# A change to a kernel

A Trainium2 kernel in Tile. Each change is traced through the code before it is run; then its result is given, and at the end why.

## The inputs

From the reference program:

~~~python
D_MODEL = 2048
BATCH = 1
SEQ = 128
DEPTH = 1
DEC_BATCH = 1
DEC_SEQ = 512
PAST_LEN = 128
GRID_W = 64
MLA_HEADS = 8
QK_NOPE = 128
QK_ROPE = 64
V_HEAD = 128
Q_LORA = 512
KV_LORA = 256
MLA_WIDTH = MLA_HEADS * V_HEAD
ROPE_AXIS_FREQS = QK_ROPE // 4
ROPE_THETA = 10000.0
Q_BLOCK = 128
RWKV_HEADS = 16
RWKV_HEAD = 64
RWKV_WIDTH = RWKV_HEADS * RWKV_HEAD
DECAY_LORA = 64
ICLR_LORA = 64
GATE_LORA = 128
MIX_WIDTH = MLA_WIDTH + RWKV_WIDTH
OFF_KV = Q_LORA
OFF_KR = OFF_KV + KV_LORA
OFF_RW = OFF_KR + QK_ROPE
RW_COLS = 3 * RWKV_WIDTH + DECAY_LORA + ICLR_LORA + GATE_LORA
IN_COLS = OFF_RW + RW_COLS
D_FF = ((8 * D_MODEL + 3 * 256 - 1) // (3 * 256)) * 256
LN_EPS = 1e-5
RMS_EPS = 1e-6
GN_EPS = 64e-5
ALPHA = (2.0 * DEPTH) ** 0.25
BETA = (8.0 * DEPTH) ** -0.25
kernel_name = "hymba_mla_rwkv7_flow_step"
F32 = jnp.float32
~~~

The reference program's inputs, by name, type and shape:

~~~text
x_prompt: float32 [1, 128, 2048]
x_sample: float32 [1, 512, 2048]
cache_ckv: float32 [1, 1, 128, 256]
cache_krope: float32 [1, 1, 128, 64]
state_wkv_fwd: float32 [1, 1, 16, 64, 64]
state_wkv_bwd: float32 [1, 1, 16, 64, 64]
c: float32 [1, 2048]
c_ctx: float32 [2048]
w_mod: float32 [1, 2048, 12288]
b_mod: float32 [1, 12288]
w_in: float32 [1, 2048, 4160]
q_norm_g: float32 [1, 512]
kv_norm_g: float32 [1, 256]
w_uq: float32 [1, 512, 1536]
w_uk: float32 [1, 256, 1024]
w_uv: float32 [1, 256, 1024]
tok_shift_mu: float32 [1, 3328]
w0_fwd: float32 [1, 1024]
w_up_fwd: float32 [1, 64, 1024]
a0_fwd: float32 [1, 1024]
a_up_fwd: float32 [1, 64, 1024]
w0_bwd: float32 [1, 1024]
w_up_bwd: float32 [1, 64, 1024]
a0_bwd: float32 [1, 1024]
a_up_bwd: float32 [1, 64, 1024]
g_up: float32 [1, 128, 1024]
k_k: float32 [1, 1024]
k_a: float32 [1, 1024]
r_k: float32 [1, 1024]
gn_g: float32 [1, 1024]
gn_b: float32 [1, 1024]
w_out: float32 [1, 2048, 2048]
ln1_g: float32 [1, 2048]
ln1_b: float32 [1, 2048]
w_ffn_gate: float32 [1, 2048, 5632]
w_ffn_up: float32 [1, 2048, 5632]
w_ffn_down: float32 [1, 5632, 2048]
ln2_g: float32 [1, 2048]
ln2_b: float32 [1, 2048]
~~~

## The kernel

This version passes the check below. Parts that the changes do not touch are left out, as marked.

~~~python
import math
from contextlib import ExitStack
import concourse.bass as bass
import concourse.tile as tile
from concourse import mybir
from concourse._compat import with_exitstack
F32 = mybir.dt.float32
F32R = mybir.dt.float32r
AF = mybir.ActivationFunctionType
ALU = mybir.AluOpType
AX = mybir.AxisListType
PSUM = bass.MemoryType.PSUM
P = 128
NS = 512
NP = 128
NT = NS + NP
HN = NT // 2
NK = NT + NP
HK = NK // 2
D = 2048
KT = D // P
FF = 5632
NFF = FF // P
NPAIR = 8
C = 64
NCH = NT // C
NWIN = 33
ALPHA = 2.0 ** 0.25
LN_EPS = 1e-5
RMS_EPS = 1e-6
GN_EPS = 64e-5
EXPH = math.exp(-0.5)
VEC = {}
_off = 0
for _n, _w in (("bmod", 192), ("qg", 4), ("kvg", 2), ("mu", 26), ("w0", 16), ("a0", 16), ("kk", 8), ("ka", 8),
               ("rk", 8), ("gng", 8), ("gnb", 8), ("ln1g", 16), ("ln1b", 16), ("ln2g", 16), ("ln2b", 16)):
    VEC[_n] = (_off, _w)
    _off += _w
NV = _off
CST = {}
_off = 0
for _n, _w in (("ident", 128), ("gmask", 128), ("lmask", 32), ("par", 2), ("blk", 128), ("cen", 128), ("blk2", 2), ("sel", 2),
               ("ones", 1), ("rot", 128), ("rst", 320)):
    CST[_n] = (_off, _w)
    _off += _w
NC_ = _off
N_S = 12
N_E = 3
N_W = 6
HSC = 1.2
N_RAW = 4
N_WS = 2
N_PART = 6
W_HOP = 1.6
M_HOP = 5.0
N_A = 20
N_K = 9
N_F = 63
N_Q = 4
N_R = 10
NORM1 = "TG"
NORM2 = "GTGV"
class Tensor:
    def __init__(self, eng):
        self.eng, self.now = eng, 0.0
    def matmul(self, out, lhsT, rhs, start, stop):
        n = 1
        for s in rhs.shape[1:]:
            n *= s
        k, m = lhsT.shape[0], lhsT.shape[-1]
        if rhs.dtype == F32R and n >= 256:
            t = n
        else:
            t = 4 * max(n, 16) * (0.25 if m <= 32 and n > 64 else 0.7 if m <= 32 else 0.8 if m <= 64 else 1.0)
        self.now += t / 2400.0
        self.eng.matmul(out, lhsT, rhs, start=start, stop=stop)
    def transpose(self, out, x, ident):
        self.now += 0.11
        self.eng.transpose(out, x, ident)
class Job:
    def __init__(self, gen, rank):
        self.gen, self.rank, self.ready, self.done, self.result = gen, rank, 0.0, False, None
class Jobs:
    def __init__(self, pe):
        self.pe, self.live = pe, []
    def spawn(self, gen, rank):
        job = Job(gen, rank)
        job.ready = self.pe.now
        self.live.append(job)
        return job
    def step(self):
        free = [j for j in self.live if not isinstance(j.ready, Job) or j.ready.done]
        for j in free:
            if isinstance(j.ready, Job):
                j.ready = self.pe.now
        now = max(self.pe.now, min(j.ready for j in free))
        job = min((j for j in free if j.ready <= now), key=lambda j: j.rank)
        self.pe.now = now
        try:
            w = next(job.gen)
            job.ready = w if isinstance(w, Job) else self.pe.now + w
        except StopIteration as e:
            job.done, job.result = True, e.value
            self.live.remove(job)
    def run(self, until=None):
        while self.live and not (until and until.done):
            self.step()
@with_exitstack
def step_kernel(ctx: ExitStack, tc: tile.TileContext, a: dict, o: dict, upto: int = 99, npairs: int = NPAIR, dbg=None):
    nc = tc.nc
    V, A, G, DMA = nc.vector, nc.scalar, nc.gpsimd, nc.sync
    T = Tensor(nc.tensor)
    cp = ctx.enter_context(tc.tile_pool(name="cp", bufs=1))
    sctx = ExitStack()
    sp = sctx.enter_context(tc.tile_pool(name="sp", bufs=1))
    acc_ps = sctx.enter_context(tc.tile_pool(name="accps", bufs=2, space=PSUM))
    m_ps = sctx.enter_context(tc.tile_pool(name="mps", bufs=3, space=PSUM))
    dram = ctx.enter_context(tc.tile_pool(name="dram", bufs=1, space=bass.MemoryType.DRAM))
    uid = [0]
    def nm(s):
        uid[0] += 1
        return f"{s}_{uid[0]}"
    def tile_(name, n, tag, bufs, dtype=F32):
        return sp.tile([P, n], dtype, tag=tag, name=nm(name), bufs=bufs)
    rctx = ExitStack()
    rp = rctx.enter_context(tc.tile_pool(name="rp", bufs=1))
    def rtile(name, n, tag, bufs, dtype=F32):
        return rp.tile([P, n], dtype, tag=tag, name=nm(name), bufs=bufs)
    def slot(name, dtype=F32):
        return rtile(name, NT, "s", N_S, dtype)
    def edge(name):
        return tile_(name, 644, "e", N_E)
    def half(name):
        return rtile(name, HN, "h", 1)
    def half5(name):
        return rtile(name, 512, "h5", 4)
    def small(name, n=16):
        return tile_(name, n, "sm", 16)
    def acc():
        return acc_ps.tile([P, 2, 512], F32, tag="acc", name=nm("acc"))
    def mps():
        return m_ps.tile([P, 512], F32, tag="m", name=nm("m"))
    def xps():
        return m_ps.tile([P, 512], F32, tag="x", name=nm("x"), bufs=1)
    vec = cp.tile([P, NV], F32, name="vec")
    DMA.dma_start(out=vec, in_=a["vecs"])
    cst = sp.tile([P, NC_], F32, name="cst")
    DMA.dma_start(out=cst, in_=a["consts"])
    def vcol(name, i=0, n=1):
        return vec[:, VEC[name][0] + i: VEC[name][0] + i + n]
    def con(name):
        return cst[:, CST[name][0]: CST[name][0] + CST[name][1]]
    ident = con("ident")
    mhalf = cp.tile([P, 16], F32, name="mhalf")
    G.memset(mhalf, -0.5)
    def tt(eng, out, x, y, op):
        eng.tensor_tensor(out=out, in0=x, in1=y, op=op)
    def ts(eng, out, x, s1, s2=None, op0=ALU.mult, op1=ALU.add):
        if s2 is None:
            eng.tensor_scalar(out=out, in0=x, scalar1=s1, scalar2=None, op0=op0)
        else:
            eng.tensor_scalar(out=out, in0=x, scalar1=s1, scalar2=s2, op0=op0, op1=op1)
    def stt(out, x, s, y, op0, op1):
        V.scalar_tensor_tensor(out=out, in0=x, scalar=s, in1=y, op0=op0, op1=op1)
    def act(out, x, f, bias=0.0, scale=1.0):
        A.activation(out, x, f, bias=bias, scale=scale)
    def derived(name, src, n, s1, s2):
        t = cp.tile([P, n], F32, name=name)
        ts(V, t, src, s1, s2)
        return t
    mu_h = derived("mu_h", vcol("mu", 0, 26), 26, 0.5, 0.0)
    mu_c = derived("mu_c", vcol("mu", 0, 26), 26, -1.0, 1.0)
    w0_h = derived("w0_h", vcol("w0", 0, 16), 16, 0.5, 0.0)
    a0_h = derived("a0_h", vcol("a0", 0, 16), 16, 0.5, 0.0)
    ka_h = derived("ka_h", vcol("ka", 0, 8), 8, 0.5, 0.0)
    ka_c = derived("ka_c", vcol("ka", 0, 8), 8, -0.5, 1.0)
    def load_raw(src):
        raw = tile_("raw", 512, "raw", N_RAW)[:, :src.shape[-1]]
        DMA.dma_start(out=raw, in_=src)
        return raw
    def split_w(r):
        n = r.shape[-1]
        hi = tile_("whi", 512, "whi", N_WS, F32R)[:, :n]
        lo = tile_("wlo", 512, "wlo", N_WS, F32R)[:, :n]
        A.copy(hi, r)
        tt(V, lo, r, hi.bitcast(F32), ALU.subtract)
        return hi, lo
    def split_x(x, mk, n=NT):
        hi, lo = mk("xh", F32R), mk("xl", F32R)
        A.copy(hi[:, :n], x)
        tt(V, lo[:, :n], x, hi[:, :n].bitcast(F32), ALU.subtract)
        return hi, lo
    def mm3(ps, w, cols, x, first, last):
        (wh, wl), (xh, xl) = w, x
        for i, (ww, xx) in enumerate(((wh, xh), (wh, xl), (wl, xh))):
            for h in range(2):
                T.matmul(ps[:, h, :HN], ww[:, cols: cols + P], xx[:, h * HN: h * HN + HN],
                         start=first and i == 0, stop=last and i == 2)
            yield 0.0
    def granule(ps, w, g, xs):
        for k in range(4):
            kt = g * 4 + k
            yield from mm3(ps, w, k * P, xs[kt], kt == 0, kt == len(xs) - 1)
    class Weights:
        def __init__(self, srcs):
            self.srcs = iter(srcs)
            self.raw, self.ahead = None, None
            self.get()
            self.get()
        def get(self):
            w, self.ahead = self.ahead, None if self.raw is None else split_w(self.raw)
            src = next(self.srcs, None)
            self.raw = None if src is None else load_raw(src)
            return w
    def big(ps, ws, xs):
        for g in range(len(xs) // 4):
            yield from granule(ps, ws.get(), g, xs)
    def tiles(srcs, n, g0=0):
        return (src[g0 + g] for src in srcs for g in range(n))
    def run(gen):
        for _ in gen:
            pass
    def pv(ps):
        return ps[:, :, :HN]
    def sv(s):
        return s[:, :NT].rearrange("p (h n) -> p h n", h=2)
    mod = cp.tile([P, 96, 2], F32, name="mod")
    def wmod_pairs(n):
        for k in range(0, KT, 2):
            raw = rtile("wm", 2 * NT, "w", N_W)[:, :1024].rearrange("p (k c) -> p k c", k=2)
            DMA.dma_start(out=raw, in_=a["w_mod"][n, k: k + 2].rearrange("k p c -> p k c"))
            yield raw[:, 0]
            yield raw[:, 1]
    def wmod_ahead(n):
        raw = [load_raw(a["w_mod"][n, kt]) for kt in range(2)]
        for kt in range(KT):
            yield raw.pop(0)
            if kt + 2 < KT:
                raw.append(load_raw(a["w_mod"][n, kt + 2]))
    def wmod_chunk(n, raws=wmod_ahead):
        ps = xps()
        for kt, raw in enumerate(raws(n)):
# ... lines 243 to 261 left out
    def mcol(kind, kt, cond):
        return mod[:, kind * 16 + kt, cond: cond + 1]
    def modulate(x, h, mk, ks, kc, kt):
        ts(V, h[:, :NS], x[:, :NS], mcol(kc, kt, 0), mcol(ks, kt, 0))
        ts(V, h[:, NS:NT], x[:, NS:NT], mcol(kc, kt, 1), mcol(ks, kt, 1))
        return split_x(h[:, :NT], mk)
    hctx = ExitStack()
    hp = hctx.enter_context(tc.tile_pool(name="hp", bufs=1))
    ct = hp.tile([P, KT, 2], F32, name="ct")
    DMA.dma_start(out=ct, in_=a["cT"])
    cs = hp.tile([P, KT, 32], F32, name="cs")
    G.memset(cs, 0.0)
    ctt = hp.tile([P, KT, 2], F32, name="ctt")
# ... lines 275 to 277 left out
    def hslot(name, dtype=F32):
        return hp.tile([P, NT], dtype, tag="hs", name=nm(name), bufs=32)
    rkv_d = [[dram.tile([P, NT], F32, name=f"rkv{i}{j}") for j in range(3)] for i in range(npairs)]
    att_d = [dram.tile([P, NT], F32, name=f"att{j}") for j in range(7)]
    mix_d = [dram.tile([P, NT], F32, name=f"mix{j}") for j in range(16)]
    x2_d = [dram.tile([P, NT], F32, name=f"xx{j}") for j in range(16)]
    def long(name):
        return rtile(name, 2 * NT, "w", N_W)
# ... lines 286 to 299 left out
    xw, xa, xl = (rp.tile([P, NT], F32R, name=n) for n in ("xw", "xa", "xl"))
    sg_d = dram.tile([P, NT], F32, name="sg_d")
# ... lines 302 to 304 left out
    order = ExitStack()
    order.enter_context(tc.manual_schedule(engines={mybir.EngineType.PE}))
    def first_mods():
        for n in range(4):
            yield from wmod_chunk(n, wmod_pairs)
            yield from wmod_chunk(4 + n, wmod_pairs)
            for kt in range(4 * n, 4 * n + 4):
                x, h = slot("x"), edge("h")
                DMA.dma_start(out=x, in_=a["xT"][kt])
                h1.append(modulate(x, h, hslot, 0, 1, kt))
    done = {"pair": 0}
    def shifted(f, p0, p1, mk=edge):
        i, j = divmod(f - 2, 3)
        for cols, t in token_shift(p0, p1, f, mk):
            DMA.dma_start(out=rkv_d[i][j][:, cols], in_=t)
        done["pair"] = (f - 1) // 3
    def low_rank():
        for cols, t in token_shift(ps0[:, 0, :HN], ps0[:, 1, :HN], 0):
            act(t[0:64], t[0:64], AF.Tanh)
            t2 = long("tx")[:, cols]
            DMA.dma_start(out=t2[64:128], in_=t[0:64])
            DMA.dma_start(out=t2[0:64], in_=t[64:128])
            A.copy(xw[0:64, cols], t[0:64])
            A.copy(xw[64:128, cols], t2[64:128])
            A.copy(xa[0:64, cols], t2[0:64])
            A.copy(xa[64:128, cols], t[64:128])
            tt(V, xl[0:64, cols], t[0:64], xw[0:64, cols].bitcast(F32), ALU.subtract)
            tt(V, xl[64:128, cols], t[64:128], xa[64:128, cols].bitcast(F32), ALU.subtract)
    def gate_input():
        for cols, t in token_shift(ps1[:, 0, :HN], ps1[:, 1, :HN], 1):
            act(t, t, AF.Tanh, scale=0.5)
            ts(V, t, t, 0.5, 0.5)
            DMA.dma_start(out=sg_d[:, cols], in_=t)
# ... lines 338 to 383 left out
    def rows(h):
        return slice(64 * h, 64 * h + 64)
    def ch(t):
        return t.rearrange("p (c t) -> p c t", t=C)
    def cc(e):
        return slice(e * C, e * C + C)
    def hrow(h):
        return rows(1 - h)
    def wide(name):
        return rtile(name, 2 * NT, "w", N_W).rearrange("p (c b t) -> p c b t", b=2, t=C)
    def h10(t):
        return t.rearrange("p (c t) -> p c t", t=32)
    nd_bufs = [rp.tile([P, 512], F32, name=f"nd{i}") for i in range(1)]
    u_bufs = [rp.tile([P, NT], F32, name=f"uf{i}") for i in range(1)]
# ... lines 398 to 407 left out
        tb = rtile("it", 272, "it", 1)
# ... lines 409 to 442 left out
        def d32(lhs, rhs):
            ps = mps()
            for e, b in blocks:
                pr = slice(32 * b, 32 * b + 32)
                T.matmul(ps[pr, 32 * e: 32 * e + 32], lhs(pr, e, b), rhs[pr, e, :], start=True, stop=True)
            return h10(ps[:, :HN])
# ... lines 449 to 478 left out
    SPL = ((0, 384), (384, 256))
    def stat_cols(sq, rhs, n, bank=mps):
        ps = bank()
        for c in range(5):
            T.matmul(ps[:, c * n: c * n + n], sq[:, c * P: c * P + P], rhs, start=True, stop=True)
        return ps
    def spread(st, n, ps2=None):
        outs = []
        w_ = P // n
        for q, (c0, w) in enumerate(SPL):
            ps = mps() if ps2 is None else ps2[:, q, :]
            for j in range(w // P):
                c = c0 // P + j
                for e in range(n):
                    lhs = st[:, c * n + e: c * n + e + 1].broadcast_to([P, w_])
                    T.matmul(ps[w_ * e: w_ * e + w_, j * P: j * P + P], lhs, ident, start=True, stop=True)
            outs.append(ps)
        return outs
    def rpow(src, n, eps, scale, floor=False):
        st = small("st")
        if floor:
            ts(V, st[:, :n], src, eps, None, ALU.max)
        else:
            ts(V, st[:, :n], src, scale, eps)
        rt = small("rt")
        tt(G, rt[:, :n], st[:, :n], mhalf[:, :n], ALU.pow)
        return rt
    def nat(d, j):
        h = j if d == 0 else 1 - j
        return slice(h * HN, h * HN + HN)
    def view(t, d, j):
        v = t[:, nat(d, j)]
        return v if d == 0 else v[:, ::-1]
    def rwkv_load(i):
        sh = {"carry": rtile("cy", 2 * C, "cy", 1)}
        raw = load_raw(a["lora"][i])
# ... lines 515 to 533 left out
    HV = [slice(0, HN), slice(HN, NT)]
# ... lines 535 to 569 left out
    def rwkv_prep(i, j, sh, u):
        r, kk = sh["r"], sh["kk"]
        ld, ta, dd, nb = (u.pop(n) for n in ("ld", "ta", "dd", "nb"))
        nk = u["nk"] = wide("nk")
        pr = u["pr"] = [wide("pr") for _ in range(2)]
        dd5 = ch(dd)
        for h in range(2):
            rh = rows(h)
            stt(nk[rh, :, h, :], ch(nb)[rh], -0.5, ch(ld)[rh], ALU.mult, ALU.mult)
            tt(V, nk[rh, :, 1 - h, :], ch(ta)[rh], ch(ld)[rh], ALU.mult)
            for d in range(2):
                es = slice(5 * d, 5 * d + 5)
                kv_, rv_ = (ch(t[rh, nat(d, j)]) for t in (kk, r))
                if d == 1:
                    kv_, rv_ = kv_[:, ::-1, ::-1], rv_[:, ::-1, ::-1]
                tt(V, pr[h][rh, es, 0, 1:C], kv_[:, :, 1:C], dd5[rh, es, 0:C - 1], ALU.mult)
                A.copy(pr[h][rh, es, 0, 0:1], kv_[:, :, 0:1])
                tt(G, pr[h][rh, es, 1, :], rv_, dd5[rh, es, :], ALU.mult)
        vr = u["vr"] = half("vr")
        A.copy(vr, view(sh["v"], 1, j))
        yield HOP["vr"]
    def rwkv_grams(i, j, sh, u):
        nk, pr, v = u["nk"], u["pr"], sh["v"]
        sv_, zv, bk = u["sv"], u["zv"], u["bk"] = wide("sv"), wide("zv"), wide("bk")
        for d in range(2):
            src = v[:, nat(0, j)] if d == 0 else u["vr"]
            es = slice(5 * d, 5 * d + 5)
            ps = mps()
            for c in range(5):
                for h in range(2):
                    T.matmul(ps[hrow(h), cc(c)], src[rows(h), cc(c)], ident[rows(h), rows(h)], start=True, stop=True)
            for h in range(2):
                A.copy(sv_[hrow(h), es, h, :], ch(ps[hrow(h), :HN]))
                V.tensor_copy(zv[hrow(h), es, h, :], ch(ps[hrow(h), :HN]))
            yield 0.0
        yield HOP["nk"]
        for e0, n in EG:
            ps = mps()
            for e in range(n):
                T.transpose(ps[:, e * P: e * P + P], nk[:, e0 + e].rearrange("p b t -> p (b t)"), ident)
            A.copy(bk[:, e0: e0 + n].rearrange("p c b t -> p (c b t)"), ps[:, :n * P])
            yield 0.0
        yield HOP["pr"]
        mab, mrb = u["mab"], u["mrb"] = ch(slot("mab")), ch(slot("mrb"))
        for e0, n in EG:
            es = slice(e0, e0 + n)
            for h in range(2):
                ps = mps()
                for e in range(n):
                    T.matmul(ps[:, e * P: e * P + P], nk[rows(h), e0 + e].rearrange("p b t -> p (b t)"),
                             pr[h][rows(h), e0 + e].rearrange("p b t -> p (b t)"), start=True, stop=True)
                ps4 = ps[:, :n * P].rearrange("p (c b t) -> p c b t", b=2, t=C)
                q = 1 - h
                A.copy(mab[rows(h), es], ps4[rows(h), :, 0, :])
                tt(V, pr[h][rows(q), es].rearrange("p c b t -> p c (b t)"),
                   ps4[rows(q)].rearrange("p c b t -> p c (b t)"),
                   con("gmask")[rows(q)].unsqueeze(1).broadcast_to([C, n, P]), ALU.mult)
                tt(V, mrb[rows(h), es], ps4[rows(h), :, 1, :],
                   con("gmask")[rows(h), C:].unsqueeze(1).broadcast_to([C, n, C]), ALU.mult)
                yield HOP["gram"]
    EG = ((0, 4), (4, 4), (8, 2))
    AFTER = {(0, 0): ("next", "next", "next", "next", "carry"), (0, 1): ("next", "final", "next", "next", "carry"),
             (1, 0): ("next", "next", None, "next", "final"), (1, 1): ("next", "next", "next", "next", None)}
    def rwkv_chain(i, j, sh, u):
        sv_, zv, bk, mrb, pr, dc, cy = u["sv"], u["zv"], u["bk"], u["mrb"], u["pr"], u["dc"], sh["carry"]
        def lanes(t, h, e):
            return t[rows(h), e: e + 6: 5, h, :]
        def lane2(t, h):
            return t[rows(h), :2 * C].rearrange("p (d v) -> p d v", v=C)
        if j == 0:
            sh["fs"] = rtile("fs", 2 * C, "fs", 2)
            sh["y"] = slot("y")
        for h in range(2):
            if j == 0:
                for d, e in ((0, 0), (1, 7)):
                    DMA.dma_start(out=sv_[rows(h), e, h, :], in_=a["states"][d, i, rows(h)])
                G.memset(sv_[rows(h), 5, h, :], 0.0)
            else:
                G.tensor_copy(lanes(sv_, h, 0), lane2(cy, h))
                G.memset(sv_[rows(h), 3, h, :], 0.0)
        for e in range(5):
            px = mps()
            for d in range(2):
                for h in range(2):
                    T.matmul(px[rows(h), cc(d)], pr[h][:, 5 * d + e, 0, :], sv_[:, 5 * d + e, h, :], start=True, stop=True)
            xs = rtile("xs", 2 * C, "xs", 2)
            A.copy(xs, px[:, :2 * C])
            yield HOP["x"]
            psg = mps()
            for d in range(2):
                for h in range(2):
                    T.matmul(psg[rows(h), cc(d)], u["u"][rows(h), cc(5 * d + e)], xs[rows(h), cc(d)], start=True, stop=True)
            A.copy(lanes(zv, 0, e), lane2(psg, 0))
            V.tensor_copy(lanes(zv, 1, e), lane2(psg, 1))
            yield HOP["s"]
            to = [AFTER[j, d][e] for d in range(2)]
            ds = [d for d in range(2) if to[d]]
            pn = mps()
            for d in ds:
                for h in range(2):
                    T.matmul(pn[rows(h), cc(d)], bk[:, 5 * d + e, h, :], zv[:, 5 * d + e, h, :], start=True, stop=True)
            sd = rtile("sd", 2 * C, "xs", 2)
            n = len(ds)
            for h in range(2):
                rh = rows(h)
                es = slice(5 * ds[0] + e, 5 * ds[-1] + e + 1, 5)
                dv = slice(ds[0] * C, ds[-1] * C + C)
                s2 = sd[rh, dv].rearrange("p (d v) -> p d v", v=C)
                tt(V, s2, pn[rh, dv].rearrange("p (d v) -> p d v", v=C), sv_[rh, es, h, :], ALU.add)
                dcb = dc[rh, es].unsqueeze(2).broadcast_to([C, n, C])
                if len(set(to[d] for d in ds)) == 1:
                    dst = lanes(sv_, h, e + 1) if to[ds[0]] == "next" and n == 2 else \
                        sv_[rh, 5 * ds[0] + e + 1: 5 * ds[0] + e + 2, h, :] if to[ds[0]] == "next" else \
                        (cy if to[ds[0]] == "carry" else sh["fs"])[rh, dv].rearrange("p (d v) -> p d v", v=C)
                    tt(V, dst, s2, dcb, ALU.mult)
                else:
                    for q, d in enumerate(ds):
                        dst = sv_[rh, 5 * d + e + 1, h, :] if to[d] == "next" else sh["fs"][rh, cc(d)]
                        tt(V, dst, s2[:, q], dcb[:, q], ALU.mult)
            yield HOP["p"] if e < 4 else 0.0
        if j == 1:
            DMA.dma_start(out=o["states"][i], in_=sh["fs"])
        y = sh["y"]
        for d in range(2):
            ps = mps()
            for c in range(5):
                e = 5 * d + c
                oc, ms = (c, slice(0, C)) if d == 0 else (4 - c, slice(None, None, -1))
                for h in range(2):
                    T.matmul(ps[rows(h), cc(oc)], sv_[:, e, h, :], pr[h][:, e, 1, :][:, ms], start=True, stop=False)
                for h in range(2):
                    T.matmul(ps[rows(h), cc(oc)], zv[rows(h), e, h, :], mrb[rows(h), e, :][:, ms], start=False, stop=True)
            if j == 0:
                A.copy(y[:, nat(d, j)], ps[:, :HN])
            else:
                tt(V, y[:, nat(d, j)], ps[:, :HN], y[:, nat(d, j)], ALU.add)
            yield 0.0
    def rwkv_bonus(i, sh):
        r, v, ks = (sh[n] for n in ("r", "v", "ks"))
        stt(ks, ks, vcol("rk", i), r, ALU.mult, ALU.mult)
        yield HOP["p"]
        for hs in HV:
            ps = mps()
            T.matmul(ps[:, :HN], con("blk"), ks[:, hs], start=True, stop=True)
            tt(V, ks[:, hs], ps[:, :HN], v[:, hs], ALU.mult)
            yield HOP["bank"]
    def rwkv_post(i, sh):
        ks, y = sh["ks"], sh["y"]
        gw = rtile("gw", P, "gw", 1)
        DMA.dma_start(out=gw, in_=a["g_up"][i])
        ysq, sg = slot("ysq"), slot("sg")
        DMA.dma_start(out=sg, in_=sg_d)
        for hs in HV:
            ps = mps()
            T.matmul(ps[:, :HN], con("cen"), y[:, hs], start=True, stop=True)
            act(ysq[:, hs], ps[:, :HN], AF.Square)
            V.tensor_copy(y[:, hs], ps[:, :HN])
            yield HOP["bank"]
        yield HOP["x"]
        ss = stat_cols(ysq, con("blk2"), 2)
        rn = rpow(ss[:, :10], 10, GN_EPS, 1.0 / 64)
        yield HOP["pow"]
        for (c0, w), ps in zip(SPL, spread(rn, 2)):
            tt(V, y[:, c0: c0 + w], y[:, c0: c0 + w], ps[:, :w], ALU.mult)
        act(y, y, AF.Identity, bias=vcol("gnb", i), scale=vcol("gng", i))
        tt(G, y, y, ks, ALU.add)
        for hs in HV:
            ps = mps()
            T.matmul(ps[:, :HN], gw, sg[:, hs], start=True, stop=True)
            tt(V, y[:, hs], y[:, hs], ps[:, :HN], ALU.mult)
            yield HOP["bank"]
        DMA.dma_start(out=mix_d[8 + i], in_=y)
    def rwkv():
        def start(i):
            while done["pair"] <= i:
                yield 1.0
            sh = yield from rwkv_load(i)
            u = yield from rwkv_decays(i, 0, sh)
            return sh, u
        def beside_first(i, sh, last):
            if last:
                yield from rwkv_post(*last)
            return sh, (yield from rwkv_decays(i, 1, sh))
        def beside_second(i, sh):
            yield from rwkv_bonus(i, sh)
            if i + 1 < npairs:
                return (yield from start(i + 1))
        sh, u = yield from start(0)
        last = None
        for i in range(npairs):
            for j in range(2):
                yield from rwkv_prep(i, j, sh, u)
                yield from rwkv_grams(i, j, sh, u)
                side = jobs.spawn(beside_second(i, sh) if j else beside_first(i, sh, last), 1)
                u["u"] = yield from inverse(u["mab"])
                yield from rwkv_chain(i, j, sh, u)
                last = (i, sh)
                yield side
                if side.result:
                    sh, u = side.result
        yield from rwkv_post(*last)
    def wmods(first):
        yield first
        for n in range(8, 24):
            yield from wmod_chunk(n)
    HOP = {"load": 4.0, "pow": 3.2, "bank": 0.3, "vr": 1.0, "nk": 2.0, "pr": 2.0, "gram": 0.3, "inv": 12.0, "d32": 1.0,
           "d32b": 1.6, "d64": 1.2, "x": 0.4, "s": 0.5, "p": 0.9}
    HOP = {k: v * HSC for k, v in HOP.items()}
    mods = jobs.spawn(first_mods(), 2)
    if upto >= 2:
        jobs.spawn(rwkv(), 0)
    mg = jobs.spawn(main(), 4)
    if upto >= 3:
        wm = jobs.spawn(wmods(mods), 2)
    jobs.run(mg)
    if upto >= 3:
        jobs.run(wm)
    hctx.close()
    if upto < 3:
        jobs.run()
        order.close()
        if dbg and "rw" in dbg:
            t = edge("dbg")
            DMA.dma_start(out=t[:, :NT], in_=mix_d[8])
            DMA.dma_start(out=dbg["rw"], in_=t[:, :NT])
        rctx.close()
        return
    SCALE = 1.0 / math.sqrt(192.0)
    actx = ExitStack()
    wctx = ExitStack()
    ap_ = actx.enter_context(tc.tile_pool(name="ap", bufs=1, reuse_waits="tile"))
    def aslot(name, dtype=F32):
        return ap_.tile([P, NT], dtype, tag="as", name=nm(name), bufs=N_A)
    def kslot(name, dtype=F32):
        return ap_.tile([P, NK], dtype, tag="ak", name=nm(name), bufs=N_K)
    def rms(j0, n, gname, width, mk):
        raw = []
        ssum = aslot("ssum")
        for j in range(n):
            t = mk("araw")
            DMA.dma_start(out=t[:, :NT], in_=att_d[j0 + j])
            raw.append(t)
            if j == 0:
                act(ssum, t[:, :NT], AF.Square)
            else:
                q = aslot("q2")
                act(q, t[:, :NT], AF.Square)
                tt(G, ssum, ssum, q, ALU.add)
        yield 5.0
        ss = stat_cols(ssum, con("ones"), 1, xps)
        rn = rpow(ss[:, :5], 5, RMS_EPS, 1.0 / width)
        yield 3.2
        pss = spread(rn, 1, acc())
        for j in range(n):
            for (c0, w), ps in zip(SPL, pss):
                stt(raw[j][:, c0: c0 + w], raw[j][:, c0: c0 + w], vcol(gname, j), ps[:, :w], ALU.mult, ALU.mult)
        return raw
    def attention():
        qn = [split_x(t, aslot) for t in (yield from rms(0, 4, "qg", 512, aslot))]
        ckv = yield from rms(4, 2, "kvg", 256, kslot)
        cks = []
        for j in range(2):
            c = ckv[j]
            A.copy(c[:, NT:NK], c[:, NS:NT])
            DMA.dma_start(out=o["ckv"][j], in_=c[:, NT:NK])
            DMA.dma_start(out=c[:, NS:NT], in_=a["ckv_c"][:, j, :])
            hi, lo = kslot("ch", F32R), kslot("cl", F32R)
            A.copy(hi, c)
            tt(V, lo, c, hi.bitcast(F32), ALU.subtract)
            cks.append((hi, lo))
        del ckv, c
        cosn, sinn = edge("cos"), edge("sin")
        DMA.dma_start(out=cosn[:, :NS], in_=a["rope"][0])
        DMA.dma_start(out=sinn[:, :NS], in_=a["rope"][1])
        def rope(x):
            ps = mps()
            T.matmul(ps, con("rot"), x[:, :NS], start=True, stop=True)
            t = aslot("rp")
            tt(V, t[:, :NS], ps, sinn[:, :NS], ALU.mult)
            tt(G, x[:, :NS], x[:, :NS], cosn[:, :NS], ALU.mult)
            tt(V, x[:, :NS], x[:, :NS], t[:, :NS], ALU.add)
        krs = kslot("krs")
        DMA.dma_start(out=krs[:, :NS], in_=att_d[6][:, :NS])
        DMA.dma_start(out=krs[:, NS:NT], in_=a["kr_c"])
        DMA.dma_start(out=krs[:, NT:NK], in_=att_d[6][:, NS:NT])
        DMA.dma_start(out=o["krope"], in_=krs[0:64, NT:NK])
        yield 6.0
        rope(krs)
        yield 0.0
        aw = Weights([x for i in range(4) for x in (a["w_uq"][8 + i], a["w_uv"][i], a["w_uq"][2 * i], a["w_uk"][2 * i],
                                                    a["w_uq"][2 * i + 1], a["w_uk"][2 * i + 1])])
        def uq():
            ps = acc()
            w = aw.get()
            for k in range(4):
                yield from mm3(ps, w, k * P, qn[k], k == 0, k == 3)
            q = aslot("q")
            act(sv(q), pv(ps), AF.Copy, scale=SCALE)
            return q
        def keys():
            wh, wl = aw.get()
            ps = acc()
            for k in range(2):
                xh, xl_ = cks[k]
                for i, (w, x) in enumerate(((wh, xh), (wh, xl_), (wl, xh))):
                    for h in range(2):
                        T.matmul(ps[:, h, :HK], w[:, k * P: k * P + P], x[:, h * HK: h * HK + HK], start=k + i == 0, stop=k * i == 2)
                    yield 0.0
            kT = kslot("kT")
            A.copy(kT.rearrange("p (h n) -> p h n", h=2), ps[:, :, :HK])
            return kT
        def values_of_pair():
            wh, wl = aw.get()
            vs = [kslot("vS"), kslot("vS")]
            for c0, n in ((0, 4), (4, 2)):
                ps = acc()
                for c in range(n):
                    i = 0
                    for k in range(2):
                        ws_ = slice(256 * k, 256 * k + 256)
                        ks_ = slice((c0 + c) * P, (c0 + c) * P + P)
                        for x, w in ((cks[k][0], wh), (cks[k][1], wh), (cks[k][0], wl)):
                            T.matmul(ps[:, c // 2, 256 * (c % 2): 256 * (c % 2) + 256], x[:, ks_], w[:, ws_], start=i == 0, stop=i == 5)
                            i += 1
                    yield 0.0
                for h in range(2):
                    (V.tensor_copy if h else A.copy)(
                        vs[h][:, c0 * P: (c0 + n) * P].rearrange("p (q c d) -> p q c d", q=n // 2, c=2),
                        ps[:, :n // 2, :].rearrange("p q (c h d) -> p q c h d", c=2, h=2)[:, :, :, h, :])
            return vs
        def softmax(ps, p):
            sm = small("smx")
            V.tensor_reduce(out=sm[:, 0:1], in_=ps, op=ALU.max, axis=AX.XY, negate=True)
            A.activation(p, ps, AF.Exp, bias=sm[:, 0:1], scale=1.0, accum_out=sm[:, 1:2])
            V.reciprocal(sm[:, 2:3], sm[:, 1:2])
            return sm[:, 2:3]
        heads = {}
        def prepare(hd):
            if hd % 2 == 0:
                qr = yield from uq()
                vs = yield from values_of_pair()
                rope(qr)
            else:
                qr, vs = (heads[hd - 1][n] for n in ("qr", "vs"))
            q = yield from uq()
            kT = yield from keys()
            heads[hd] = dict(q=q, qr=qr, kT=kT, vs=vs, vS=vs[hd % 2], out=aslot("att"))
        def scores(hd, qb):
            hh, rr = heads[hd], rows(hd % 2)
            qs = slice(qb * P, qb * P + P)
            ps = acc()
            for hf in range(2):
                hs = slice(hf * HN, hf * HN + HN)
                T.matmul(ps[:, hf, :HN], hh["q"][:, qs], hh["kT"][:, hs], start=True, stop=False)
                T.matmul(ps[:, hf, :HN], hh["qr"][rr, qs], krs[rr, hs], start=False, stop=True)
                yield 0.0
            p = aslot("P")
            rc = softmax(pv(ps), sv(p))
            ts(G, p, p, rc, 0.0)
            return p
        def prompt_scores(hd):
            hh, rr = heads[hd], rows(hd % 2)
            ps = mps()
            T.matmul(ps[:, :P], hh["q"][:, NS:NT], hh["kT"][:, NT:NK], start=True, stop=False)
            T.matmul(ps[:, :P], hh["qr"][rr, NS:NT], krs[rr, NT:NK], start=False, stop=True)
            p = hh["pp"] = ap_.tile([P, 2 * P], F32, tag="pp", name=nm("pp"), bufs=1)
            rc = softmax(ps[:, :P].unsqueeze(1), p[:, :P].unsqueeze(1))
            ts(G, p[:, :P], p[:, :P], rc, 0.0)
        def prompt_turn(hd):
            p = heads[hd]["pp"]
            ps = mps()
            T.transpose(ps[:, :P], p[:, :P], ident)
            A.copy(p[:, P:2 * P], ps[:, :P])
        def prompt_values(hd):
            hh = heads[hd]
            ps = mps()
            T.matmul(ps[:, :P], hh["vS"][:, NT:NK], hh["pp"][:, P:2 * P], start=True, stop=True)
            A.copy(hh["out"][:, NS:NT], ps[:, :P])
        def turned(p):
            pt = aslot("PT")
            pp = acc()
            for h_, (c0, w) in enumerate(SPL):
                for c in range(w // P):
                    T.transpose(pp[:, h_, c * P: c * P + P], p[:, c0 + c * P: c0 + c * P + P], ident)
            for h_, (c0, w) in enumerate(SPL):
                (V.tensor_copy if h_ else A.copy)(pt[:, c0: c0 + w], pp[:, h_, :w])
            return pt
        def values(hd, qb, pt):
            hh = heads[hd]
            qs = slice(qb * P, qb * P + P)
            if qb == 0:
                hh["po"] = xps()
            for c in range(5):
                T.matmul(hh["po"][:, qs], hh["vS"][:, c * P: c * P + P], pt[:, c * P: c * P + P], start=c == 0, stop=c == 4)
            if qb == 3:
                A.copy(hh["out"][:, :NS], hh["po"])
                DMA.dma_start(out=mix_d[hd], in_=hh["out"])
        yield from prepare(0)
        ps_ = [(yield from scores(0, 0)), (yield from scores(0, 1))]
        for n in range(32):
            hd, qb = divmod(n, 4)
            if n + 2 >= 32:
                yield 3.0
            pt = turned(ps_.pop(0))
            yield 0.0
            if qb == 1 and hd < 7:
                yield from prepare(hd + 1)
            if n + 2 < 32:
                ps_.append((yield from scores(*divmod(n + 2, 4))))
            if qb < 3:
                (prompt_scores, prompt_turn, prompt_values)[qb](hd)
            if n + 2 >= 32:
                yield 1.5
            values(hd, qb, pt)
            yield 0.0
    def gated(ps, f, kind, res, out):
        g = [mcol(kind, f, cnd) for cnd in range(2)]
        stt(out[:, 0:320], ps[:, 0, :320], g[0], res[:, 0:320], ALU.mult, ALU.add)
        stt(out[:, 320:512], ps[:, 1, :192], g[0], res[:, 320:512], ALU.mult, ALU.add)
        stt(out[:, 512:640], ps[:, 1, 192:320], g[1], res[:, 512:640], ALU.mult, ALU.add)
    def wout_half():
        wp = wctx.enter_context(tc.tile_pool(name="wp", bufs=1, reuse_waits="tile"))
        def wslot(name, dtype=F32, tag="ws", bufs=16):
            return wp.tile([P, NT], dtype, tag=tag, name=nm(name), bufs=bufs)
        ms = []
        for j in range(8):
            t = wslot("mx", F32, "wx", 4)
            DMA.dma_start(out=t, in_=mix_d[j])
            ms.append(split_x(t, wslot))
        ws = Weights(tiles([a["w_out"][f] for f in range(KT)], 2))
        yield 3.0
        for f in range(KT):
            x = wslot("xr", F32, "wx", 4)
            DMA.dma_start(out=x, in_=a["xT"][f])
            ps = acc()
            yield from big(ps, ws, ms)
            gated(ps, f, 2, x, x)
            DMA.dma_start(out=x2_d[f], in_=x)
    def second():
        yield from attention()
        actx.close()
        yield from wout_half()
    jobs.spawn(second(), 3)
    jobs.run()
    order.close()
    wctx.close()
    rctx.close()
    if dbg and "mix" in dbg:
        for j in range(16):
            t = edge("dbg")
            DMA.dma_start(out=t[:, :NT], in_=mix_d[j])
            DMA.dma_start(out=dbg["mix"][j], in_=t[:, :NT])
    sctx.close()
    if upto < 4:
        return
    fp = ctx.enter_context(tc.tile_pool(name="fp", bufs=1, reuse_waits="tile"))
    b_ps = ctx.enter_context(tc.tile_pool(name="bps", bufs=8, space=PSUM))
    def ftile(name, n, tag, bufs, dtype=F32):
        return fp.tile([P, n], dtype, tag=tag, name=nm(name), bufs=bufs)
    def fslot(name, dtype=F32):
        return ftile(name, NT, "fs", N_F, dtype)
    def tmp(name, dtype=F32):
        return ftile(name, HN, "ev", 8, dtype)
    def bank():
        return b_ps.tile([P, 512], F32, tag="b", name=nm("b"))
    idn = fp.tile([P, P], F32, name="idn")
    DMA.dma_start(out=idn, in_=a["consts"][:, CST["ident"][0]: CST["ident"][0] + P])
    one = fp.tile([P, P], F32, name="one")
    G.memset(one, 1.0)
    H1, H2 = slice(0, HN), slice(HN, NT)
    def split_to(x, hi, lo):
        A.copy(hi, x)
        tt(V, lo, x, hi.bitcast(F32), ALU.subtract)
    def operands(n, first, eng=V):
        out = [None] * n
        def second(b1, b2):
            p1, h2_, l2_ = fslot("p1", F32R), fslot("p2", F32R), fslot("p2", F32R)
            split_to(b1[:, H1], p1[:, H1], p1[:, H2])
            tt(G, b1[:, H1], b1[:, H2], b1[:, H1], ALU.subtract)
            split_to(b2, h2_, l2_)
            tt(G, b1[:, H2], b2[:, H2], b1[:, H2], ALU.subtract)
            return b1, b2, p1, h2_, l2_
        def third(b1, b2, p1, h2_, l2_):
            ht, lt, hu, lu = fslot("t1", F32R), fslot("t1", F32R), fslot("t2", F32R), fslot("t2", F32R)
            split_to(b1, ht, lt)
            tt(eng, b2[:, H2], b2[:, H2], b1[:, H1], ALU.subtract)
            tt(eng, b2[:, H1], b2[:, H1], b2[:, H2], ALU.subtract)
            split_to(b2, hu, lu)
            return {1: (p1[:, H1], p1[:, H2]), 2: (h2_[:, H1], l2_[:, H1]), 3: (h2_[:, H2], l2_[:, H2]),
                    5: (ht[:, H1], lt[:, H1]), 7: (ht[:, H2], lt[:, H2]), 6: (hu[:, H2], lu[:, H2]), 4: (hu[:, H1], lu[:, H1])}
        for t in range(n + 2):
            if t < n:
                out[t] = first(t)
            if 0 <= t - 1 < n:
                out[t - 1] = second(*out[t - 1])
            if 0 <= t - 2 < n:
                out[t - 2] = third(*out[t - 2])
        return out
    ORDER = (1, 6, 7, 5, 2, 4, 3)
    class Quads:
        def __init__(self, gen):
            self.gen = gen(self)
            self.buf = []
            for _ in range(N_Q - 1):
                self.push()
        def push(self):
            u = next(self.gen, None)
            if u is not None:
                self.buf.append(u)
        def get(self):
            self.push()
            return self.buf.pop(0)
        def load(self, src):
            w = src.shape[-1]
            raw = ftile("raw", 512, "raw", N_R)[:, :w]
            DMA.dma_start(out=raw, in_=src)
            return raw
        def split(self, r):
            w = r.shape[-1]
            hi, lo = ftile("qh", 512, "qh", N_Q, F32R)[:, :w], ftile("ql", 512, "ql", N_Q, F32R)[:, :w]
            split_to(r, hi, lo)
            return hi, lo
        def plain(self, srcs):
            raw = []
            srcs = list(srcs)
            for n in range(len(srcs) + 4):
                if n < len(srcs):
                    raw.append(self.load(srcs[n]))
                if n >= 4:
                    yield self.split(raw.pop(0))
        def units(self, pairs):
            nxt = None
            for n, src in enumerate(pairs):
                ng = src.shape[1]
                gs = range(ng)
                q = nxt or {}
                nxt = {}
                for k in (0, 2, 3, 1):
                    for g in gs:
                        if (k, g) not in q:
                            q[k, g] = self.load(src[k, g])
                def ahead(k):
                    if n + 1 < len(pairs):
                        for g in range(pairs[n + 1].shape[1]):
                            nxt[k, g] = self.load(pairs[n + 1][k, g])
                for g in gs:
                    yield self.split(q[0, g])
                s3 = {}
                for g in gs:
                    s3[g] = ftile("raw", 512, "raw", N_R)[:, :src.shape[-1]]
                    tt(G, s3[g], q[0, g], q[2, g], ALU.subtract)
                    tt(V, q[2, g], q[2, g], q[3, g], ALU.add)
                    tt(V, q[0, g], q[2, g], q[0, g], ALU.subtract)
                    yield self.split(q[0, g])
                for g in gs:
                    yield self.split(s3.pop(g))
                ahead(0)
                for g in gs:
                    yield self.split(q.pop((2, g)))
                ahead(2)
                for g in gs:
                    yield self.split(q[1, g])
                    tt(G, q[1, g], q[1, g], q.pop((0, g)), ALU.subtract)
                for g in gs:
                    yield self.split(q.pop((3, g)))
                ahead(3)
                for g in gs:
                    yield self.split(q.pop((1, g)))
                ahead(1)
    def strassen(qs, ops, ng, out):
        npr = len(ops) // ng
        for m in ORDER:
            ps = bank()[:, :HN]
            for g in range(ng):
                wh, wl = qs.get()
                for k in range(npr):
                    xh, xl_ = ops[g * npr + k][m]
                    cs_ = slice(k * P, k * P + P)
                    for i, (w, x) in enumerate(((wh, xh), (wh, xl_), (wl, xh))):
                        T.matmul(ps, w[:, cs_], x, start=i + k + g == 0, stop=i == 2 and k == npr - 1 and g == ng - 1)
            if m == 1:
                u1 = tmp("u1")
                A.copy(u1, ps)
            elif m == 6:
                u2 = tmp("u2")
                tt(V, u2, ps, u1, ALU.add)
            elif m == 7:
                u3 = tmp("u3")
                tt(V, u3, ps, u2, ALU.add)
            elif m == 5:
                tt(V, u2, ps, u2, ALU.add)
                out(1, 1, ps, u3)
            else:
                out(*{2: (0, 0, ps, u1), 4: (1, 0, ps, u3), 3: (0, 1, ps, u2)}[m])
    def gated(kind, f, zz):
        def out(m, n, ps, u):
            c = tmp("c")
            tt(V, c, ps, u, ALU.add)
            for o_, w, cnd in ((0, 192, 0), (192, 128, 1)) if n else ((0, HN, 0),):
                z = zz[m][:, n * HN + o_: n * HN + o_ + w]
                stt(z, c[:, o_: o_ + w], mcol(kind, f + m, cnd), z, ALU.mult, ALU.add)
        return out
    class Norm:
        def __init__(self):
            self.s1 = self.s2 = self.c = None
        def add(self, z):
            if self.c is None:
                self.c = fslot("nc")
                for hs in (H1, H2):
                    ps = bank()
                    T.matmul(ps[:, :HN], one, z[:, hs], start=True, stop=True)
                    act(self.c[:, hs], ps[:, :HN], AF.Copy, scale=1.0 / P)
                self.s1, self.s2 = fslot("ns1"), fslot("ns2")
                tt(V, self.s1, z, self.c, ALU.subtract)
                act(self.s2, self.s1, AF.Square)
            else:
                d, q = fslot("nd"), fslot("nq")
                tt(V, d, z, self.c, ALU.subtract)
                act(q, d, AF.Square)
                tt(G, self.s1, self.s1, d, ALU.add)
                tt(V, self.s2, self.s2, q, ALU.add)
        def done(self, eps):
# ... lines 1192 to 1213 left out
    def normed(z, how, mean, rstd):
        if how != "T":
            tt(G if how == "G" else V, z, z, mean, ALU.add)
            tt(V, z, z, rstd, ALU.mult)
            return
        for hs in (H1, H2):
            ps = bank()[:, :HN]
            T.matmul(ps, idn, z[:, hs], start=True, stop=False)
            T.matmul(ps, one[0:1, :], mean[0:1, hs], start=False, stop=True)
            tt(V, z[:, hs], ps, rstd[:, hs], ALU.mult)
    NF2 = NFF // 2
    h_d = [dram.tile([P, NT], F32, name=f"hd{j}") for j in range(NFF)]
    z_d = [dram.tile([P, NT], F32, name=f"zd{j}") for j in range(16)]
# ... lines 1227 to 1231 left out
    def sequence(q):
        yield from q.plain(a["w_out"][f][2 + g] for f in range(KT) for g in range(2))
        yield from q.units(w_pairs)
    qs = Quads(sequence)
    def loaded(src, name):
        t = fslot(name)
        DMA.dma_start(out=t, in_=src)
        return t
# ... lines 1240 to 1293 left out
        def gate(m, n, ps, u):
            t = s[m][:, n * HN: n * HN + HN]
            tt(V, t, ps, u, ALU.add)
            act(t, t, AF.Silu)
        def up(m, n, ps, u):
            t, c = s[m][:, n * HN: n * HN + HN], tmp("c")
            tt(V, c, ps, u, ALU.add)
            tt(G, t, t, c, ALU.mult)
# ... lines 1302 to 1328 left out
def _constants():
    import numpy as np
    c = np.zeros((P, NC_), np.float32)
    def put(name, m):
        c[:, CST[name][0]: CST[name][0] + CST[name][1]] = m
# ... lines 1334 to 1360 left out
    cos = np.tile(np.cos(ang.astype(np.float64)).T, (4, 1))
    sin = np.tile(np.sin(ang.astype(np.float64)).T, (4, 1))
# ... lines 1363 to 1372 left out
    def ftiles(w):
        k, f = w.shape
        return ca(w.reshape(k // 512, 4, P, f // P, P).transpose(3, 0, 2, 1, 4).reshape(f // P, k // 512, P, 512))
# ... lines 1376 to 1378 left out
    def rw_order(m):
        parts = [m[..., 3072:3200], m[..., 3200:3328]]
        for i in range(NPAIR):
            parts += [m[..., 1024 * j + P * i: 1024 * j + P * i + P] for j in range(3)]
        return parts
    out["w_in"] = ftiles(np.concatenate(rw_order(rw) + [q, kv, kr, kr], 1))
    def cols(v):
        return v.reshape(-1, P).T
# ... lines 1387 to 1408 left out
    def quads(w, n):
        k, f = w.shape
        w = w.reshape(k // (2 * n * P), n, 2, P, f // (2 * P), 2, P)
        return ca(w.transpose(4, 5, 2, 0, 3, 1, 6).reshape(f // (2 * P), 4, k // (2 * n * P), P, n * P))
# ... lines 1413 to 1420 left out
_OUTS = {"yT": (KT, P, NT), "ckv": (2, P, P), "krope": (64, P), "states": (NPAIR, P, 2, C)}
def kernel(**inputs):
# ... lines 1423 to 1427 left out
    for name, v in _layout(inputs).items():
        arrays[f"in_{name}_dram"] = v
        a[name] = nc.dram_tensor(f"in_{name}_dram", v.shape, F32, kind="ExternalInput").ap()
    for name, shape in _OUTS.items():
        o[name] = nc.dram_tensor(f"out_{name}_dram", shape, F32, kind="ExternalOutput").ap()
# ... lines 1433 to 1442 left out
~~~

## The check

Each version is built for the chip and then run in the instruction-level simulator with its race detector on. The run must end, and the outputs must be finite and agree with the reference within bounds. A version can fail by a data race, a semaphore race, a deadlock, NaN or inf, wrong values, a read of memory that it has not written, or a refusal by the build. The simulator fills memory that was never written with NaN and refuses most reads of bytes that still belong to an earlier tile. Tile gives a tile its slot at its first write; tiles of one tag take their slots in the order in which the code first writes them, while other ready work may be reordered; a deadlock over slots is found when the kernel is built.

## Change 1, to the kernel above

~~~diff
--- before.py
+++ after.py
@@ -54,7 +54,7 @@
 W_HOP = 1.6
 M_HOP = 5.0
 N_A = 20
-N_K = 9
+N_K = 8
 N_F = 63
 N_Q = 4
 N_R = 10
@@ -1023,7 +1023,7 @@
     if upto < 4:
         return
     fp = ctx.enter_context(tc.tile_pool(name="fp", bufs=1, reuse_waits="tile"))
-    b_ps = ctx.enter_context(tc.tile_pool(name="bps", bufs=8, space=PSUM))
+    b_ps = ctx.enter_context(tc.tile_pool(name="bps", bufs=8, space=PSUM, reuse_waits="tile"))
     def ftile(name, n, tag, bufs, dtype=F32):
         return fp.tile([P, n], dtype, tag=tag, name=nm(name), bufs=bufs)
     def fslot(name, dtype=F32):
~~~

### Trace

1. The diff, hunk by hunk.
 - `N_K = 9` becomes 8. `kslot` passes it as `bufs` for tag "ak" in pool `ap`, with tiles of [128, 768] F32. No shape or index changes.
 - `b_ps`, eight PSUM banks under tag "b" for the last phase, gains `reuse_waits="tile"`.

2. Space. The first hunk removes 768 × 4 = 3072 bytes per partition and the second adds no bytes. `b_ps` is still 8 × 2 KiB, which is exactly the 16 KiB of PSUM per partition in the Trainium skill's PSUM page. Space closes.

3. Order of first writes under "ak". `rms(4, 2, "kvg", 256, kslot)` writes two raw tiles. The `hi, lo = kslot("ch", F32R), kslot("cl", F32R)` loop writes four more, so six are live at most. The raw tiles are last read by `A.copy(hi, c)`, the subtraction and the DMA to `o["ckv"]`. After these, the four splits in `cks` remain, because `keys` and `values_of_pair` read them up to the last heads. `krs` also stays to the end, since every `scores` call reads it. The permanent load is 5 slots, leaving 3 of 8 (4 of 9 before).

4. `prepare(0)`: two "vS" tiles and one "kT" make 5 + 3 = 8. This fits.

5. `prepare(1)`, at n = 1 (hd 0, qb 1). Is kT(0) dead by then? No: `scores(0, 3)` is issued by `ps_.append((yield from scores(*divmod(n + 2, 4))))`, after `prepare(1)`. With both "vS" tiles and kT(0) live, all 8 slots are taken and kT(1) is a ninth. Its write, `A.copy(kT.rearrange(...), ps[:, :, :HK])`, waits and holds one "acc" tile. "acc" has `bufs=2`; the other one was evacuated by the `act(sv(q), pv(ps), AF.Copy, scale=SCALE)` of `uq`. So `scores(0, 3)` takes the second acc, reads kT(0) for the last time, and a slot comes free for kT(1). This wait is met.

6. `prepare(2)`, at n = 5 (hd 1, qb 1), before `scores(1, 3)` and `values(1, 1)`. Live tiles under "ak" are:
 - the permanent 5;
 - kT(1), still to be read by `scores(1, 3)`;
 - vs[1] of pair 0, still to be read by `values(1, 1)` to `values(1, 3)`.

 vs[0] of pair 0 was last read by `values(0, 3)` at n = 3, and kT(0) is dead. Seven are held, so one is free.

7. `values_of_pair` in that call. The first trip (c0 = 0) fills one acc. `A.copy` writes the new vs[0], which takes slot 8. `V.tensor_copy` to the new vs[1] needs a ninth and waits, keeping this acc. The second trip (c0 = 4) fills the other acc; its h = 1 copy writes the same slotless vs[1] and waits too. Both acc tiles are now held.

8. Can PE go on? `rope(qr)` uses `mps` and passes. Then `q = yield from uq()` calls `acc()` and its first matmul needs a third acc slot. PE's order is fixed by `tc.manual_schedule(engines={mybir.EngineType.PE})`, so the attention's later matmuls cannot overtake it. A free "ak" slot needs `scores(1, 3)` to finish with kT(1), or `values(1, 3)` with vs[1]; both are PE work behind that matmul. The cycle is: vs[1] copy → slot → `scores(1, 3)` → PE order → `uq` matmul → acc → vs[1] copy.

9. Does this count contradict the passing 9? With 9, the seven held tiles plus both new "vS" tiles make 9, so both acc tiles drain. kT(2) is the tenth, but its waiting copy holds only one acc. `scores(1, 3)` takes the other and frees kT(1), as in step 5. The constant 9 is therefore consistent with the count and is the minimum for this order.

10. Can another job break the cycle? `rwkv` jobs use "m" banks and the `rp` pool, with none of their tiles in tag "ak" or "acc" in the printed lines. `main` and `wmods` were run out by `jobs.run(mg)` and `jobs.run(wm)` before `second()` is spawned. No other holder can give back either resource.

11. The `b_ps` hunk. Do its banks change who writes or reads? `bank()` still gives eight separate banks, each opened by `start=True` in the printed `strassen`, `Norm.add` and `normed`. The keyword changes how reuse is waited on, and that stays open. It belongs to code after `sctx.close()`, past the attention.

12. Ranking. The slot cycle at `prepare(2)` follows from the fixed PE order and the order of first writes, on every schedule, and would be found when the kernel is built. The open point on `b_ps` could only come later. The forecast is a deadlock over "ak" and "acc".

Verdict before the run: it deadlocks (chance of passing: 3 in 100).

### Result

The version deadlocked.

~~~text
DeadlockException: Deadlock detected!
Tile gw_2744_15732 (needed by I-15733, InstDMACopy from kernel.py::719) is waiting for a slot of tag 'gw' of pool 'rp' (bufs=1); all of that tag's slots are held by gw_2400_13823.
Tile vr_2517_14534 (needed by I-14535, InstTensorCopy from kernel.py::589) is waiting for a slot of tag 'h' of pool 'rp' (bufs=1); all of that tag's slots are held by vr_2342_13570.
Tile vS_2223_12871 (needed by I-12919, InstTensorCopy from kernel.py::896) is waiting for a slot of tag 'ak' of pool 'ap' (bufs=8); all of that tag's slots are held by ch_2003_11750, ch_2005_11757, cl_2004_11751, cl_2006_11758, kT_2139_12455, krs_2009_11765, vS_2056_11945, vS_2222_12870.
Tile acc_2237_12941 (needed by I-12948, InstMatmult from kernel.py::76) is waiting for a slot of tag 'acc' of pool 'accps' (bufs=2); all of that tag's slots are held by acc_2224_12872, acc_2234_12920.
Tile whi_2245_12984 (needed by I-12986, InstTensorCopy from kernel.py::185) is waiting for a slot of tag 'whi' of pool 'sp' (bufs=2); all of that tag's slots are held by whi_2219_12864, whi_2238_12942.
Tile raw_2384_13771 (needed by I-13772, InstDMACopy from kernel.py::179) is waiting for a slot of tag 'raw' of pool 'sp' (bufs=4); all of that tag's slots are held by raw_2240_12946, raw_2247_12988, raw_2310_13369, raw_2321_13430.
Tile it_2554_14728 (needed by I-14729, InstMemset from kernel.py::409) is waiting for a slot of tag 'it' of pool 'rp' (bufs=1); all of that tag's slots are held by it_2385_13781.
If the tiles on a line above must be live at the same time, raise bufs= for their tag or give some of them another tag.
  line 1433, in kernel: with tile.TileContext(nc, schedule_with_timeline_sim=True) as tc:
~~~

## Trying a fix

Steps 6 to 8 found this: `vS_2223_12871` is the ninth "ak" tile of `prepare(2)`, `acc_2224_12872` and `acc_2234_12920` await its copy, and `acc_2237_12941` is the blocked `uq`. Values wait until `values(1, 3)`, because only `values(2, 0)` reads them; this keeps `N_K = 8`.

~~~diff
--- before.py
+++ after.py
@@ -857,5 +857,5 @@
         rope(krs)
         yield 0.0
-        aw = Weights([x for i in range(4) for x in (a["w_uq"][8 + i], a["w_uv"][i], a["w_uq"][2 * i], a["w_uk"][2 * i],
+        aw = Weights([x for i in range(4) for x in (a["w_uq"][8 + i], a["w_uq"][2 * i], a["w_uk"][2 * i], a["w_uv"][i],
                                                     a["w_uq"][2 * i + 1], a["w_uk"][2 * i + 1])])
         def uq():
@@ -908,11 +908,15 @@
             if hd % 2 == 0:
                 qr = yield from uq()
-                vs = yield from values_of_pair()
                 rope(qr)
             else:
-                qr, vs = (heads[hd - 1][n] for n in ("qr", "vs"))
+                qr = heads[hd - 1]["qr"]
             q = yield from uq()
             kT = yield from keys()
-            heads[hd] = dict(q=q, qr=qr, kT=kT, vs=vs, vS=vs[hd % 2], out=aslot("att"))
+            heads[hd] = dict(q=q, qr=qr, kT=kT, out=aslot("att"))
+            if hd % 2:
+                heads[hd]["vS"] = heads[hd - 1]["vs"][1]
+        def prepare_values(hd):
+            vs = yield from values_of_pair()
+            heads[hd].update(vs=vs, vS=vs[0])
         def scores(hd, qb):
             hh, rr = heads[hd], rows(hd % 2)
@@ -966,4 +970,5 @@
                 DMA.dma_start(out=mix_d[hd], in_=hh["out"])
         yield from prepare(0)
+        yield from prepare_values(0)
         ps_ = [(yield from scores(0, 0)), (yield from scores(0, 1))]
         for n in range(32):
@@ -982,4 +987,6 @@
                 yield 1.5
             values(hd, qb, pt)
+            if qb == 3 and hd % 2 and hd < 7:
+                yield from prepare_values(hd + 1)
             yield 0.0
     def gated(ps, f, kind, res, out):
~~~

At n = 5 the five permanent tiles, old vs[1], kT(1) and kT(2) make 8. After `values(1, 3)`, the five, kT(2) and two new "vS" tiles again make 8. Odd heads keep the wait of step 5. The weight order follows the calls. The risks are the changed PE interleaving with `rwkv`, whose left-out lines may share tags, and `reuse_waits="tile"` on `b_ps`. Chance of passing: 85 in 100.

The patched version passed the check.

The patched version passed with `N_K = 8` and `reuse_waits="tile"` on `b_ps` kept; it was not run on a chip. The patch cures the fault for the check. The price is an order: the next pair's values now come only after the last `values` call of the odd head before it, `values(1, 3)` for heads 2 and 3. "only `values(2, 0)` reads them" is false: it is the first reader, and later `values` calls and `prompt_values` of heads 2 and 3 read them too.

## Why change 1 failed

The rule comes from the fixed PE order and the bounded tags: a matmul may not need an "acc" tile whose draining copy waits for a slot that a later matmul must free. `tc.manual_schedule(engines={mybir.EngineType.PE})` keeps `scores(1, 3)` behind the matmuls of `uq`. Before the change the ninth slot protected these lines, since it let both "acc" tiles drain.

On a chip. The build stops while the instructions are being ordered, so no program exists and nothing reaches a chip.

The trace in hindsight. The steps that decided it, 6 to 8, hold. The message's holder list bears out their count, and its waiting matmul fits `uq`, where `acc()` comes before `aw.get()`.

Step 9 calls nine the minimum "for this order", and that condition matters: the patched version passes with eight because it changes the order. Step 10 rested on printed lines, with `inverse` and `rwkv_decays` left out; the listed holders of "ak" and "acc" include no tile of theirs. Its list of what `rwkv` uses is too short: `rwkv_load` also takes a "raw" tile of pool `sp` through `load_raw`, and `rpow` takes "sm" tiles of that pool, but neither tag is on the cycle. Step 11's doubt over `reuse_waits="tile"` on `b_ps` is settled for this check only, since the patched version keeps it and passes; how the keyword works stays open here.

To carry over. When a slot count shrinks, count the live tiles at each first write in the fixed PE order, and check whether a copy left waiting for a slot holds every PSUM tile that the matmuls before the freeing read still need.
